# Five-layer transformer with mixed attention kinds, adaptive modulation and gated feed-forward

A Trainium2 kernel in raw Bass, and a series of changes to it. Each change is traced through the code, then its result is given.

The kernel runs five layers over 256 tokens of width 1024, with attention of kind swa, gla, fox, swa and b2, each followed by a gated feed-forward. Sync streams weight units into six raw slots; the scalar engine rounds each into whi, and the vector or GPSIMD engine subtracts to get wlo, so the tensor engine can form each product from three partial products. Modulation vectors are accumulated by the vector engine from adar, transposed by the tensor engine into bank 2 and reduced back into MOD. Attention layers other than gla run as a pipelined list of jobs whose scores alternate between bank pairs 0-1 and 2-3. All engines run independently and are ordered only by explicit semaphore counts.

## The inputs

The reference program's inputs, by name, type and shape:

~~~text
x: float32 [1, 256, 1024]
c: float32 [1, 1024]
ada_w: float32 [4, 1024, 6144]
ada_b: float32 [4, 6144]
norm_gain: float32 [4, 2, 1024]
ffn_w_gu: float32 [4, 1024, 5632]
ffn_w_down: float32 [4, 2816, 1024]
swa_w_in: float32 [2, 1024, 1536]
swa_sinks: float32 [2, 16]
swa_w_o: float32 [2, 1024, 1024]
gla_w_in: float32 [1, 1024, 3088]
gla_w_gate_up: float32 [1, 16, 512]
gla_b_gate: float32 [1, 512]
gla_head_norm: float32 [1, 256]
gla_w_o: float32 [1, 1024, 1024]
fox_w_in: float32 [1, 1024, 3088]
fox_b_f: float32 [1, 16]
fox_w_o: float32 [1, 1024, 1024]
final_norm: float32 [1024]
c_2: float32 [1, 1024]
w_ada_2: float32 [1, 1024, 6144]
b_ada_2: float32 [1, 6144]
norm1_g_2: float32 [1, 1024]
w_in_2: float32 [1, 1024, 3072]
q_norm_a_2: float32 [1, 64]
k_norm_a_2: float32 [1, 64]
q_norm_b_2: float32 [1, 64]
k_norm_b_2: float32 [1, 64]
rel_bias_2: float32 [32, 12]
lambda_q1_2: float32 [1, 64]
lambda_k1_2: float32 [1, 64]
lambda_q2_2: float32 [1, 64]
lambda_k2_2: float32 [1, 64]
subln_g_2: float32 [1, 128]
w_out_2: float32 [1, 1024, 1024]
norm2_g_2: float32 [1, 1024]
w_up_2: float32 [1, 1024, 5632]
conv_w_2: float32 [1, 3, 5632]
conv_b_2: float32 [1, 5632]
w_down_2: float32 [1, 2816, 1024]
~~~

## The kernel

This version passes the check below. Parts that the changes do not touch are left out, as marked.

~~~python
from contextlib import ExitStack
import math
import numpy as np
import concourse.bass as bass
from concourse import mybir
F32 = mybir.dt.float32
F32R = mybir.dt.float32r
BF16 = mybir.dt.bfloat16
ACT = mybir.ActivationFunctionType
ALU = mybir.AluOpType
AXX = mybir.AxisListType.X
P = 128
D = 1024
S = 256
C = D // P
FF = 2816
STEPS = FF // 256
UC = 256
UNIT = 2048
RAW = 6
CV = 3
ADA_UNITS = 12
EPS = 1e-6
NEG = -1.0e30
HD = 64
DK = 128
TAU = 16.0
SUB = 16
CLAMP = 40.0 * TAU
LAMBDA_INIT = 0.8 - 0.6 * math.exp(0.0)
KINDS = ("swa", "gla", "fox", "swa", "b2")
IN_UNITS = {"swa": 6, "gla": 12, "fox": 12, "b2": 12}
OUT_UNITS = 4
FFN_UNITS = 3 * STEPS
# ... lines 35 to 40 left out
CST_AT, CST_N = columns([("cos", S), ("sin", S), ("perm", P), ("ident", P), ("ones", P), ("halves", P),
                         ("causal", S), ("window", S), ("chunk", 64), ("lncount", 2 * S), ("reset", S)])
PAR_AT, PAR_N = columns([("c", 16), ("ada_b", 48 * 5), ("gain", 8 * 11), ("conv", 16 * STEPS), ("qkn", 4),
                         ("subln", 1), ("bgate", 4), ("hnorm", 2), ("lam", 4), ("sinks", 32), ("bf", 1),
                         ("rel", 12), ("gateup", 512)])
class Plan:
    def __init__(self, kinds):
        self.kinds = kinds
        self.n = len(kinds)
# ... lines 50 to 81 left out
    def h_count(self, n):
        return 12 * n - (8 if self.final_norm is not None and n > self.final_norm else 0)
    def split_norm(self, n):
        return n - (self.final_norm is not None and n > self.final_norm)
# ... lines 86 to 94 left out
def program(nc, weights, ada, x_in, cst_in, par_in, w16_in, onehot_in, scratch, out, kinds=KINDS):
    plan = Plan(kinds)
    L = plan.n
    U = plan.units
    ctx = ExitStack()
    with ctx:
        def sb(name, shape, dt=F32):
            return ctx.enter_context(nc.sbuf_tensor(name, shape, dt))
        def sem(name):
            return ctx.enter_context(nc.semaphore(name))
# ... lines 105 to 109 left out
        X = sb("X", [P, C, S])
        XN = sb("XN", [P, C, S])
        hhi = sb("hhi", [P, C, S], F32R)
        hlo = sb("hlo", [P, C, S], F32R)
        QT = sb("QT", [P, 8, S])
        KT = sb("KT", [P, 8, S])
        SCR = sb("SCR", [P, 6, 512])
        ahi = sb("ahi", [P, 2, 512], F32R)
        alo = sb("alo", [P, 2, 512], F32R)
        CST = sb("CST", [P, CST_N])
        PAR = sb("PAR", [P, PAR_N])
        w16hi = sb("w16hi", [P, 2, P], F32R)
        w16lo = sb("w16lo", [P, 2, P], F32R)
        RB = sb("RB", [P, 2, S])
        MOD = sb("MOD", [P, 2, 48])
        AFF = sb("AFF", [P, 2, C])
        CC = sb("CC", [P, 16])
        NM = sb("NM", [P, 4, 2])
        SK = sb("SK", [P, 4, 2])
        DEN = sb("DEN", [P, 4, 2])
        RD = sb("RD", [P, 4, 2])
# ... lines 131 to 135 left out
        EL = sb("EL", [P, 16])
        zeros = sb("zeros", [16, 512], BF16)
        LC = sb("LC", [16, 3, S])
        V = XN[:].rearrange("p c s -> p (c s)").rearrange("p (t n) -> p t n", t=2)
        PS = ctx.enter_context(nc.psum_tensor("PS", [P, 8, 512], F32))
        bank = [PS[:, i, :] for i in range(8)]
        IB = [0, 1, 4, 5]
        def cst(name, n, a=0):
            return CST[:, CST_AT[name] + a:CST_AT[name] + a + n]
        def par(name, n, a=0):
            return PAR[:, PAR_AT[name] + a:PAR_AT[name] + a + n]
        ident, ones = cst("ident", P), cst("ones", P)
        def two(ap):
            return ap.rearrange("p (a b) -> p a b", a=2)
        def bc(ap, n):
            return ap.unsqueeze(1).to_broadcast([P, n, ap.shape[1]])
        par_in_s, cst_in_s, x_in_s, w16_in_s, oh_in_s = (sem(n) for n in ("par_loaded", "cst_loaded", "x_loaded", "w16_loaded", "onehot_loaded"))
# ... lines 153 to 220 left out
        def wait_split(eng, u, add_vec=0, add_pool=0):
            if plan.pool_unit[u]:
                eng.wait_ge(lo_pool, plan.pool_count[u] + add_pool)
            else:
                eng.wait_ge(lo_vec, plan.vec_count[u] + add_vec)
        def ada_col(a):
            return (a // ADA_UNITS) % 2, 4 * (a % ADA_UNITS)
        o_hi0 = {k: 8 * kinds.index(k) for k in kinds}
        GV = (["z"] + ["ls"] + [f"scan{h}" for h in range(4)] + ["qe", "dq", "dqc", "qf", "dk", "kd"]
# ... lines 230 to 232 left out
        GA = (["alow", "abs", "eneg", "ln1p", "el", "eb", "eq", "ek"] + [f"ef{h}" for h in range(4)]
              + sum([[f"sq{h}", f"ln{h}", f"rt{h}"] for h in range(4)], []))
        GP = ["alow", "gate", "kt0", "kt1"] + [f"at{h}" for h in range(4)] + [f"up{c}{h}" for c in range(3) for h in range(4)] + ["o"] + [f"sum{h}" for h in range(4)]
# ... lines 236 to 238 left out
        flat_scr = SCR[:].rearrange("p a b -> p (a b)")
        def heads(ap):
            return ap.rearrange("p (h s) -> p h s", h=4)
        G_TMP, G_B, G_QF = (heads(flat_scr[:, 1024 * i:1024 * i + 1024]) for i in range(3))
        G_QE, G_KD = heads(adar[:, 0, 0:1024]), heads(adar[:, 0, 1024:2048])
        G_KDT, G_ST = heads(adar[:, 1, 0:1024]), heads(adar[:, 1, 1024:2048])
        G_AT = acc[:, 0, :]
        def flat(ap):
            return ap.rearrange("p h s -> p (h s)")
        def g_kf(h):
            return flat(G_TMP if h % 2 else G_KD).rearrange("p (c b s) -> p c b s", c=4, b=4)
        def gla_act(act, root):
            def step(name, ins):
                assert GA[step.n] == name
                step.n += 1
                ins.then_inc(g_act, 1)
# ... lines 255 to 282 left out
            def out_hi(h):
                for e in range(2):
                    act.wait_ge(g_vec, gv[f"og{h}{e}"])
                    act.activation(hhi[:, 2 * h + e, :], SCR[:, 5, S * e:S * e + S], ACT.Copy).then_inc(o_hi, 1)
# ... lines 287 to 299 left out
            def step(name, ins):
                assert GV[step.n] == name
                step.n += 1
                ins.then_inc(g_vec, 1)
                v.wait_ge(g_vec, gv[name])
# ... lines 305 to 359 left out
            def step(name, ins):
                assert GP[step.n] == name
                step.n += 1
                ins.then_inc(g_pe, 1)
# ... lines 364 to 401 left out
                        step(f"up{c}{h}", m)
            step("o", m)
            for h in range(4):
                pe.wait_ge(g_act, ga[f"sq{h}"])
                for e in range(2):
                    m = pe.matmul(bank[h][:, 0:S], ones, SCR[:, h % 2, S * e:S * e + S], start=(e == 0), stop=(e == 1))
                step(f"sum{h}", m)
        block = ctx.enter_context(nc.Block())
        @block.sync
        def _(sp):
            def load_unit(u, add=0, more=0):
                s_ = u % RAW
                loop = not isinstance(add, int)
                src = weights[bass.ds(sp.snap(u + more) if loop else u, 1)].rearrange("a p n -> p (a n)")
                if u >= RAW:
                    if plan.pool_unit[u - RAW]:
                        need = plan.pool_count[u - RAW] + 2 * add
                        sp.wait_ge(lo_pool, sp.snap(need) if loop else need)
                    else:
                        need = plan.vec_count[u - RAW] + 4 * add
                        sp.wait_ge(lo_vec, sp.snap(need) if loop else need)
                if loop:
                    sp.nop()
                sp.dma_start(raw[:, s_, :], src).then_inc(raw_in[s_], 16)
            def load_ada(a):
                loop = not isinstance(a, int)
                for h in range(2):
                    src = ada[bass.ds(sp.snap(2 * a + h) if loop else 2 * a + h, 1)].rearrange("a p n -> p (a n)")
                    if loop or a:
                        need = 8 * (a - 1) + 4 * (h + 1)
                        sp.wait_ge(ada_acc, sp.snap(need) if loop else need)
                    if loop:
                        sp.nop()
                    sp.dma_start(adar[:, h, :], src).then_inc(ada_in[h], 16)
            sp.dma_start(PAR[:], par_in).then_inc(par_in_s, 16)
            load_ada(0)
            sp.dma_start(X[:], x_in).then_inc(x_in_s, 16)
            sp.dma_start(CST[:], cst_in).then_inc(cst_in_s, 16)
            sp.dma_start(SCR[:, 4, 0:2 * P], w16_in).then_inc(w16_in_s, 16)
            sp.dma_start(SCR[0:32, 5, :], onehot_in).then_inc(oh_in_s, 16)
            load_ada(1)
            load_ada(2)
            load_ada(3)
            for l, kind in enumerate(kinds):
                if l == 0:
                    for i in range(3):
# ... lines 448 to 465 left out
                if kind == "gla":
                    sp.wait_ge(g_vec, len(GV))
                with sp.Fori(0, 5) as i:
                    for st in range(2):
# ... lines 470 to 476 left out
            load_unit(U - 1)
            sp.wait_ge(x_ready, 8 * plan.norms)
            sp.dma_start(out, X[:]).then_inc(out_s, 16)
            sp.wait_ge(out_s, 16)
        @block.gpsimd
        def _(pool):
            def lo(u, add=0):
                if not plan.pool_unit[u]:
                    return
                pool.wait_ge(hi_done, u + 1 + 6 * add)
                pool.tensor_tensor(wlo[:, u % CV, :], raw[:, u % RAW, :], whi[:, u % CV, :].bitcast(F32), ALU.subtract).then_inc(lo_pool, 1)
            pool.wait_ge(cst_in_s, 16)
            if has_b2:
# ... lines 490 to 496 left out
            for l, kind in enumerate(kinds):
                for i in range(IN_UNITS[kind]):
                    lo(plan.uin[l] + i + 2)
                if kind == "b2":
                    def bias_load(g):
                        if g == 0:
                            for h in range(2):
                                pool.wait_ge(bias_out[h], 16 * 6)
                            pool.wait_ge(ada_acc, 8 * ADA_UNITS * L)
                        if g >= 2:
                            pool.wait_ge(bias_in[g % 2], 32 * (g // 2))
# ... lines 508 to 510 left out
                        for qt in range(2):
                            src = bass.AP(tensor=scratch.tensor, offset=h0 * P * 512 + P - 1 + P * (1 - qt),
                                          ap=[[511, P], [P * 512, nh], [1, S]])
                            dst = adar[:, g % 2, :].rearrange("p (h t s) -> p h t s", h=4, t=2)[:, 0:nh, qt, :]
                            pool.dma_start(dst, src).then_inc(bias_in[g % 2], 16)
                    def bias_mask(g):
                        pool.wait_ge(bias_in[g % 2], 32 * (g // 2 + 1))
                        for h in range(2):
                            t = adar[:, g % 2, h * 512:h * 512 + 512]
                            pool.tensor_tensor(t, t, cst("lncount", 512), ALU.add).then_inc(bias_add, 1)
# ... lines 521 to 523 left out
                for it in range(len(jobs[l]) + 1):
# ... lines 525 to 529 left out
                    if j >= 0:
                        g, qt, nk, diff = jobs[l][j]
                        if not diff:
                            J = job0[l] + j
                            pool.wait_ge(att_den, J + 1)
                            t = two(SCR[:, J % 3, :])[:, :, 0:nk]
                            pool.tensor_tensor(t, t, RD[:, J % 4, :].unsqueeze(2).to_broadcast([P, 2, nk]), ALU.mult).then_inc(p_norm, 1)
                for i in range(OUT_UNITS):
                    lo(plan.uout[l] + i + 2)
# ... lines 539 to 541 left out
                def act_lo(s_, add=0):
                    pool.wait_ge(ahi_done, STEPS * l + s_ + 1 + 2 * add)
                    pool.tensor_tensor(alo[:, s_ % 2, :], SCR[:, 3, :], ahi[:, s_ % 2, :].bitcast(F32), ALU.subtract).then_inc(alo_done, 1)
# ... lines 545 to 553 left out
        def _(act):
            n_link = [0]
            def link(ins):
                n_link[0] += 1
                ins.then_inc(act_link, 1)
                act.wait_ge(act_link, n_link[0])
            def hi(u, add=0):
                act.wait_ge(raw_in[u % RAW], 16 * (u // RAW + 1) + 16 * add)
                if u >= CV:
                    act.wait_ge(pe_unit, u - CV + 1 + 6 * add)
                act.activation(whi[:, u % CV, :], raw[:, u % RAW, :], ACT.Copy).then_inc(hi_done, 1)
            def softmax_set():
                act.preload_act_table_set("natural_log_exp_and_others")
            def root(dst_log, dst, src, width, eps=epsb):
                link(act.activation(dst_log, src, ACT.Ln, scale=1.0 / width, bias=eps[:]))
                return act.activation(dst, dst_log, ACT.Exp, scale=-0.5)
            def norm(n):
# ... lines 571 to 576 left out
                act.wait_ge(norm_sum, n + 1)
                root(RB[:, 0, :], RB[:, 1, :], bank[3][:, 0:S], D).then_inc(norm_r, 1)
                if n != plan.final_norm:
                    m = plan.split_norm(n)
# ... lines 581 to 588 left out
            if has_b2:
# ... lines 590 to 594 left out
                act.wait_ge(pro_pe, 13)
                act.activation(lam[:, 2:4], bank[7][:, 0:2], ACT.Exp).then_inc(pro_act, 1)
                for h in range(2):
                    act.wait_ge(bias_out[h], 16 * 6)
# ... lines 599 to 601 left out
            for l, kind in enumerate(kinds):
# ... lines 603 to 608 left out
                def aux_copy(i):
# ... lines 610 to 613 left out
                    src = bank[IB[i % 4]][:]
                    act.activation(SCR[:, a % 2, :], src, ACT.Copy if kind == "swa" else ACT.Square).then_inc(aux_in if kind == "b2" else ev_act, 1)
                def aux_root(i):
                    a = aux0[l] + aux.index(i)
                    act.wait_ge(aux_pe, a + 1)
                    if a > aux0[l]:
                        act.wait_ge(aux_roots, a - aux0[l])
                    root(SCR[:, 2, :], SCR[:, 3 + a % 2, :], bank[6 + a % 2][:], HD).then_inc(aux_roots, 1)
                for i in range(IN_UNITS[kind]):
                    hi(u0 + i + 2)
                    if i in aux:
                        aux_copy(i)
                    else:
# ... lines 627 to 639 left out
                        else:
                            if i < 8:
                                dst, fn, sc = (QT if i < 4 else KT)[:, 2 * (i % 4):2 * (i % 4) + 2, :], ACT.Copy, 1.0
                            else:
                                dst, fn, sc = V[:, :, UC * (i - 8):UC * (i - 7)], ACT.Copy, 1.0
                        act.activation(dst, two(src), fn, scale=sc).then_inc(ev_act, 1)
                    if kind == "b2" and i - 1 in aux:
                        aux_root(i - 1)
# ... lines 648 to 659 left out
                for it in range(n + 5):
                    if it < n:
                        J = j0 + it
# ... lines 663 to 672 left out
                    if 0 <= j < n:
                        J = j0 + j
                        g, qt, nk, diff = jobs[l][j]
                        act.wait_ge(pt_ready, J + 1)
                        if J >= 2:
                            act.wait_ge(pv_done, J - 1)
                        w = (1 if diff else 2) * nk
                        act.activation(pt[J % 2][:, 0:w], bank[4 + J % 2][:, 0:w], ACT.Copy).then_inc(pt_read, 1)
                    j = it - 3
                    if 0 <= j < n and j % 2 == 1:
                        g, qt, nk, diff = jobs[l][j]
                        if not diff:
                            act.wait_ge(pv_done, j0 + j + 1)
                            act.activation(hhi[:, g, :], bank[6 + g % 2][:, 0:S], ACT.Copy).then_inc(o_hi, 1)
                        else:
                            k = g - 4
                            act.wait_ge(pv_done, j0 + j + 1)
                            act.activation(SCR[:, 5, 0:S], bank[6 + g % 2][:, 0:S], ACT.Square).then_inc(d_sq, 1)
                            act.wait_ge(d_sum, k + 1)
                            root(RB[:, 0, :], RB[:, 1, :], bank[6 + g % 2][:, S:2 * S], P, epsd).then_inc(d_root, 1)
                            act.wait_ge(d_o, k + 1)
                            act.activation(hhi[:, g, :], SCR[:, 5, S:2 * S], ACT.Copy).then_inc(o_hi, 1)
                for i in range(OUT_UNITS):
                    hi(plan.uout[l] + i + 2)
                norm(plan.norm[l] + 1)
                f = plan.uffn[l]
                def ffn_gate(s_, add=0):
                    first = isinstance(add, int)
                    if kind == "b2":
                        for h in range(2):
                            act.wait_ge(pe_unit, (f if s_ == 0 else f + 2 + 3 * (s_ - 1)) + h + 1 + 6 * add)
                            if not (first and s_ == 0):
                                act.wait_ge(a32_done, STEPS * l + s_ + 2 * add)
                            for t in range(2):
# ... lines 707 to 713 left out
                    else:
# ... lines 715 to 717 left out
                        src = bank[0][:]
                    act.activation(SCR[:, 2, :], src, ACT.Silu).then_inc(sg_done, 1)
                def ffn_hi(s_, add=0):
                    act.wait_ge(a32_done, STEPS * l + s_ + 1 + 2 * add)
                    act.activation(ahi[:, s_ % 2, :], SCR[:, 3, :], ACT.Copy).then_inc(ahi_done, 1)
# ... lines 723 to 737 left out
        def _(v):
            n_link = [0]
            def link(ins):
                n_link[0] += 1
                ins.then_inc(vec_link, 1)
                v.wait_ge(vec_link, n_link[0])
            def lo(u, add=0):
                if plan.pool_unit[u]:
                    return
                v.wait_ge(hi_done, u + 1 + 6 * add)
                v.tensor_tensor(wlo[:, u % CV, :], raw[:, u % RAW, :], whi[:, u % CV, :].bitcast(F32), ALU.subtract).then_inc(lo_vec, 1)
            def ada_sum(a, h, par_, blk, first=False):
                v.wait_ge(ada_in[h], 16 * a + 16)
                dst = acc[:, par_, :]
                for k in range(4):
                    w = adar[:, h, 512 * k:512 * k + 512]
                    cc = CC[:, 8 * blk + 4 * h + k:8 * blk + 4 * h + k + 1]
                    if h == 0 and k == 0:
                        if not first:
                            v.wait_ge(ada_t, a - 1)
                        v.tensor_scalar(dst, w, cc, None, ALU.mult).then_inc(ada_acc, 1)
                    else:
                        v.wait_ge(ada_acc, 8 * a + 4 * h + k)
                        v.scalar_tensor_tensor(out=dst, in0=w, scalar=cc, in1=dst, op0=ALU.mult, op1=ALU.add).then_inc(ada_acc, 1)
            def ada_reduce(a, lp, col, bias_col):
                v.wait_ge(ada_t, a + 1)
                m = MOD[:, lp, bass.ds(col, 4)]
                v.tensor_reduce(m, bank[2][:].rearrange("p (a b) -> p a b", b=P), AXX, ALU.add).then_inc(ada_mod, 1)
                v.wait_ge(ada_mod, 2 * a + 1)
                v.tensor_tensor(m, m, PAR[:, bass.ds(PAR_AT["ada_b"] + bias_col, 4)], ALU.add).then_inc(ada_mod, 1)
            def blk_of(l):
                return 1 if kinds[l] == "b2" else 0
            def ada_all(a):
                l = a // ADA_UNITS
                for h in range(2):
                    ada_sum(a, h, a % 2, blk_of(l), first=a < 2)
            def ada_read(a):
                l, j = divmod(a, ADA_UNITS)
                ada_reduce(a, l % 2, 4 * j, 48 * l + 4 * j)
            def affine(l, which):
                v.wait_ge(ada_mod, 2 * (ADA_UNITS * l + (3 if which == 0 else 9)) + 2)
                sc = MOD[:, l % 2, 8 + 24 * which:16 + 24 * which]
                v.scalar_tensor_tensor(out=AFF[:, which, :], in0=sc, scalar=1.0, in1=par("gain", 8, 8 * plan.norm[l] + 8 * which),
                                       op0=ALU.add, op1=ALU.mult).then_inc(aff_s, 1)
                v.wait_ge(aff_s, 2 * l + which + 1)
            def norm(n, l=None, which=0):
                v.wait_ge(norm_r, n + 1)
                c = plan.h_count(n)
                def lows(q):
                    m = plan.split_norm(n)
                    v.wait_ge(norm_hi, 4 * m + q + 1)
                    v.tensor_tensor(hlo[:, 2 * q:2 * q + 2, :], XN[:, 2 * q:2 * q + 2, :], hhi[:, 2 * q:2 * q + 2, :].bitcast(F32), ALU.subtract).then_inc(norm_lo, 1)
                for q in range(4):
                    s_ = slice(2 * q, 2 * q + 2)
                    v.tensor_tensor(XN[:, s_, :], X[:, s_, :], bc(RB[:, 1, :], 2), ALU.mult).then_inc(norm_h, 1)
                    c += 1
                    v.wait_ge(norm_h, c)
# ... lines 795 to 811 left out
            lq = par("lam", 4).rearrange("p (a b) -> p a b", b=2)
            v.tensor_tensor(lam[:, 0:2], lq[:, :, 0], lq[:, :, 1], ALU.mult).then_inc(pro_vec, 1)
            v.wait_ge(pro_act, 2)
            v.tensor_tensor(w16lo[:].rearrange("p a b -> p (a b)"), SCR[:, 4, 0:2 * P], w16hi[:].rearrange("p a b -> p (a b)").bitcast(F32), ALU.subtract).then_inc(pro_vec, 1)
# ... lines 816 to 832 left out
            for l, kind in enumerate(kinds):
# ... lines 834 to 841 left out
                def aux_read(i):
                    k = aux.index(i)
                    a = aux0[l] + k
                    if kind == "swa":
                        rt = SCR[:, a % 2, :]
                        s_, n_ = reads[l, i]
                        v.wait_ge(s_, n_)
                        link(v.tensor_tensor(two(SCR[:, 2, :]), two(rt), bc(cst("cos", S), 2), ALU.mult))
                        v.wait_ge(aux_pe, a + 1)
                        link(v.tensor_tensor(two(SCR[:, 3, :]), two(bank[6 + a % 2][:]), bc(cst("sin", S), 2), ALU.mult))
                        if i < 4:
                            v.tensor_tensor(QT[:, 2 * i:2 * i + 2, :], two(SCR[:, 2, :]), two(SCR[:, 3, :]), ALU.add).then_inc(aux_done, 1)
                        else:
                            for kv in range(4):
                                src = slice(64 * (kv % 2), 64 * (kv % 2) + 64)
                                for half in range(2):
                                    e = v.tensor_tensor(KT[64 * half:64 * half + 64, kv, :], two(SCR[:, 2, :])[src, kv // 2, :],
                                                        two(SCR[:, 3, :])[src, kv // 2, :], ALU.add)
                            e.then_inc(aux_done, 1)
                        v.wait_ge(aux_done, a + 1)
                    else:
                        v.wait_ge(aux_roots, a - aux0[l] + 1)
                        dst = QT if i in (0, 1, 6, 7) else KT
                        t0 = {0: 0, 1: 2, 2: 0, 3: 2, 6: 4, 7: 6, 8: 4, 9: 6}[i]
                        gcol = (0 if i in (0, 1) else 1 if i in (2, 3) else 2 if i in (6, 7) else 3)
                        v.scalar_tensor_tensor(out=dst[:, t0:t0 + 2, :].rearrange("p a b -> p (a b)"), in0=bank[IB[i % 4]][:], scalar=par("qkn", 1, gcol),
                                               in1=SCR[:, 3 + a % 2, :], op0=ALU.mult, op1=ALU.mult).then_inc(aux_done, 1)
                        v.wait_ge(aux_done, a + 1)
                for i in range(IN_UNITS[kind]):
                    lo(u0 + i + 2)
                    if l == 0 and i < 6:
                        ada_all(4 + i)
                        if i >= 1:
                            ada_read(4 + i - 1)
                    if l == 0 and i == 5:
                        for a in (10, 11):
                            ada_read(a - 1)
                            ada_all(a)
                        ada_read(11)
                    if l > 0 and i == 2:
                        ada_all(ADA_UNITS * l + 11)
                    if l > 0 and i == 4:
                        ada_read(ADA_UNITS * l + 11)
                    if i - 1 in aux:
                        aux_read(i - 1)
                if kind == "fox":
                    v.wait_ge(small_pe, 1)
                    v.tensor_scalar(LC[:, 0, :], bank[2][0:16, 0:S], par("bf", 1)[0:16], None, ALU.add).then_inc(lc_done, 1)
                    v.wait_ge(lc_act, 1)
                    link(v.scalar_tensor_tensor(out=LC[:, 0, :], in0=LC[:, 0, :], scalar=0.0, in1=LC[:, 1, :], op0=ALU.min, op1=ALU.subtract))
                    link(v.tensor_tensor_scan(LC[:, 1, :], ones[0:16, 0:1].to_broadcast([16, S]), LC[:, 0, :], 0.0, ALU.mult, ALU.add))
                    v.tensor_scalar(LC[:, 2, :], LC[:, 1, :], -8.0, None, ALU.mult)
                    v.tensor_scalar(LC[:, 0, :], LC[:, 1, :], 8.0, None, ALU.mult).then_inc(lc_done, 1)
                if kind == "gla":
                    gla_vec(v)
                n = len(jobs[l])
                j0 = job0[l]
                for it in range(n + 5):
                    if it < n:
                        J = j0 + it
                        g, qt, nk, diff = jobs[l][it]
                        v.wait_ge(s_ready, J + 1)
                        if it >= 3:
                            v.wait_ge(pt_ready, J - 2)
                        t = two(SCR[:, J % 3, :])[:, :, 0:nk]
                        if kind == "b2":
                            if diff:
                                v.wait_ge(bias_in[g % 2], 32 * (g // 2 + 1))
                                mask = bc(adar[:, g % 2, S * qt:S * qt + S], 2)
                            else:
                                v.wait_ge(bias_add, 2 * (g + 1))
                                mask = adar[:, g % 2, 0:1024].rearrange("p (h t s) -> p h t s", h=2, t=2)[:, :, qt, :]
                        elif kind == "swa" and qt == 1:
                            mask = bc(cst("window", S), 2)
                        elif qt == 1:
                            mask = bc(cst("causal", S), 2)
                        else:
                            mask = bc(cst("causal", P, P), 2)
                        v.scalar_tensor_tensor(out=t, in0=PS[:, 2 * (J % 2):2 * (J % 2) + 2, 0:nk], scalar=HD ** -0.5, in1=mask,
                                               op0=ALU.mult, op1=ALU.add).then_inc(s_masked, 1)
                        v.wait_ge(s_masked, J + 1)
                        nm = NM[:, J % 4, :]
                        mx = v.tensor_reduce(nm, t, AXX, ALU.max, negate=True)
                        if kind == "swa":
                            link(mx)
                            k = 16 * kinds[:l].count("swa") + 2 * g
                            link(v.tensor_tensor(nm, nm, nsink[:, k:k + 2], ALU.min))
                            v.tensor_tensor(SK[:, J % 4, :], nm, par("sinks", 2, k), ALU.add).then_inc(st_max, 1)
                        else:
                            mx.then_inc(st_max, 1)
                    j = it - 1
                    if 0 <= j < n:
                        J = j0 + j
                        g, qt, nk, diff = jobs[l][j]
                        v.wait_ge(att_exp, J + 1)
                        den, rd = DEN[:, J % 4, :], RD[:, J % 4, :]
                        if kind == "swa":
                            link(v.tensor_tensor(den, den, SK[:, J % 4, :], ALU.add))
                        if not diff:
                            v.reciprocal(rd, den).then_inc(att_den, 1)
                        else:
                            link(v.reciprocal(rd, den))
                            t = two(SCR[:, J % 3, :])
                            link(v.tensor_tensor(rd, rd, lam[:, 6:8], ALU.mult))
                            link(v.tensor_scalar(t[:, 0, :], t[:, 0, :], rd[:, 0:1], None, ALU.mult))
                            v.scalar_tensor_tensor(out=t[:, 0, :], in0=t[:, 1, :], scalar=rd[:, 1:2], in1=t[:, 0, :], op0=ALU.mult, op1=ALU.add).then_inc(p_comb, 1)
                            v.wait_ge(p_comb, comb_of[l, j])
                    j = it - 3
                    if 0 <= j < n and j % 2 == 1:
                        g, qt, nk, diff = jobs[l][j]
                        o = 8 * l + g
                        if not diff:
                            v.wait_ge(o_hi, o + 1)
                            v.tensor_tensor(hlo[:, g, :], bank[6 + g % 2][:, 0:S], hhi[:, g, :].bitcast(F32), ALU.subtract).then_inc(o_lo, 1)
                        else:
                            k = g - 4
                            v.wait_ge(d_root, k + 1)
                            if k:
                                v.wait_ge(o_lo, o)
# ... lines 961 to 966 left out
                for i in range(OUT_UNITS):
                    lo(plan.uout[l] + i + 2)
                    v.wait_ge(pe_unit, plan.uout[l] + i + 1)
                    if i == 0:
                        v.wait_ge(ada_mod, 2 * (ADA_UNITS * l + 5) + 2)
                    for t in range(2):
                        k = 2 * i + t
# ... lines 974 to 980 left out
                def ffn_act(s_, add=0):
                    if kind == "b2":
                        for h in range(2):
# ... lines 984 to 987 left out
                            for tap in range(2):
                                for t in range(2):
# ... lines 990 to 992 left out
                                    if tap:
                                        v.wait_ge(cv_vec, base + 1 + t)
                                    v.scalar_tensor_tensor(out=dst, in0=src, scalar=PAR[:, bass.ds(w, 1)], in1=dst, op0=ALU.mult, op1=ALU.add).then_inc(cv_vec, 1)
                        v.wait_ge(cv_vec, 8 * s_ + 8 + 16 * add)
                        val = SCR[:, 1, :]
# ... lines 998 to 1030 left out
        def _(pe):
            def split_product(o, w, h, first, last):
                for n_, (a, b) in enumerate(((0, 0), (0, 1), (1, 0))):
                    m = pe.matmul(o, w(a), h(b), start=first and n_ == 0, stop=last and n_ == 2, skip_group_check=True)
                return m
            def unit_ready(u, add=0):
                wait_split(pe, u, 4 * add, 2 * add)
            hs = (hhi, hlo)
            ws = (whi, wlo)
            acts = (ahi, alo)
            def project(u, b, token_major=False, before=None):
                unit_ready(u)
                for t in range(2):
# ... lines 1044 to 1060 left out
            def norm_parts(m):
                def before(c):
                    if c % 2 == 0:
                        pe.wait_ge(norm_lo, 4 * m + c // 2 + 1)
                return before
            def ada_turn(a, par_, first=False):
                pe.wait_ge(ada_acc, 8 * a + 8)
                if not first:
                    pe.wait_ge(ada_mod, 2 * a)
                for k in range(4):
                    m = pe.transpose(bank[2][:, P * k:P * k + P], acc[:, par_, P * k:P * k + P], ident)
                m.then_inc(ada_t, 1)
            pe.wait_ge(cst_in_s, 16)
            if has_b2:
# ... lines 1075 to 1080 left out
                pe.wait_ge(pro_vec, 2)
                pe.matmul(bank[7][:, 0:2], ones, lam[:, 0:2], start=True, stop=True).then_inc(pro_pe, 1)
            for a in range(4):
                ada_turn(a, a % 2, first=a == 0)
            for l, kind in enumerate(kinds):
# ... lines 1086 to 1090 left out
                def aux_product(i):
                    a = aux0[l] + aux.index(i)
                    if kind == "swa":
                        s_, n_ = reads[l, i]
                        pe.wait_ge(s_, n_)
                        w = cst("perm", P)
                    else:
                        pe.wait_ge(aux_in, a - aux0[l] + 1)
                        w = cst("halves", P)
                    if a >= 2:
                        pe.wait_ge(aux_done, a - 1)
                    pe.matmul(bank[6 + a % 2][:], w, SCR[:, a % 2, :], start=True, stop=True).then_inc(aux_pe, 1)
                token = {"swa": (5,), "gla": (4, 5, 6, 7), "fox": (8, 9, 10, 11), "b2": (4, 5, 10, 11)}[kind]
                before = norm_parts(plan.split_norm(plan.norm[l]))
                for i in range(IN_UNITS[kind]):
                    if i >= 4:
                        s_, n_ = reads[l, i - 4]
                        if s_ is ev_vec:
                            pe.wait_ge(aux_done, aux0[l] + aux.index(i - 4) + 1)
                        else:
                            pe.wait_ge(s_, n_)
                    project(u0 + i, IB[i % 4], i in token, before if i == 0 else None)
                    if i - 1 in aux:
                        aux_product(i - 1)
                    if l == 0 and i < 6:
                        ada_turn(4 + i, i % 2)
                    if l == 0 and i == 5:
                        ada_turn(10, 0)
                        ada_turn(11, 1)
                    if l > 0 and i == 3:
                        ada_turn(ADA_UNITS * l + 11, 1)
                def narrow(w):
                    pe.wait_ge(ada_mod, 2 * (ADA_UNITS * l + 12))
                    for c in range(C):
                        m = split_product(bank[2][0:16, 0:S], lambda a: (w16hi, w16lo)[a][:, w, 16 * c:16 * c + 16], lambda x: hs[x][:, c, :], c == 0, c == C - 1)
                    return m
                ea, ev = reads_end[l]
                pe.wait_ge(ev_act, ea)
                if aux:
                    pe.wait_ge(aux_done, aux0[l] + len(aux))
                if jobs[l]:
                    pe.wait_ge(ada_mod, 2 * ADA_UNITS * (l + 1))
                if kind == "fox":
                    narrow(1).then_inc(small_pe, 1)
                    pe.wait_ge(lc_done, 2)
                if kind == "gla":
                    gla_pe(pe, narrow)
                n = len(jobs[l])
                j0 = job0[l]
                for it in range(n + 5):
                    if it < n:
                        J = j0 + it
                        g, qt, nk, diff = jobs[l][it]
                        if it >= 2:
                            pe.wait_ge(s_masked, J - 1)
# ... lines 1146 to 1156 left out
                    if 0 <= j < n:
                        J = j0 + j
# ... lines 1159 to 1171 left out
                    if 0 <= j < n:
                        J = j0 + j
# ... lines 1174 to 1190 left out
                for i in range(OUT_UNITS):
                    project(plan.uout[l] + i, IB[i], False, (lambda c: pe.wait_ge(o_lo, 8 * l + c + 1)) if i == 0 else None)
                sum_squares(plan.norm[l] + 1)
                f = plan.uffn[l]
# ... lines 1195 to 1204 left out
                def bank_free(s_, b, add):
                    if kind == "b2":
                        pe.wait_ge(cv_vec, 8 * (s_ - 1) + 4 * b + 4 + 16 * add)
                    else:
                        pe.wait_ge(sg_done if b == 0 else a32_done, STEPS * l + s_ + 2 * add)
# ... lines 1210 to 1234 left out
def t5_bucket(rel):
    n = np.abs(rel)
    nf = np.maximum(n, 1).astype(np.float32)
    large = 8 + (np.log(nf / np.float32(8)) / np.float32(math.log(2048 / 8)) * np.float32(8)).astype(np.int32)
    return np.where(rel > 0, 16, 0) + np.where(n < 8, n, np.minimum(large, 15))
def constants():
    t = np.arange(S)
    p = np.arange(P)
    out = np.zeros((P, CST_N), np.float32)
    def put(name, a):
        out[:, CST_AT[name]:CST_AT[name] + a.shape[1]] = a
    inv = np.float32(1.0) / (np.float32(150000.0) ** (np.arange(0, HD, 2, dtype=np.float32) / np.float32(HD)))
    ang = inv[p % 32][:, None] * t.astype(np.float32)[None, :]
    put("cos", np.cos(ang))
    put("sin", np.sin(ang) * np.where(p % 64 < 32, -1.0, 1.0)[:, None])
    put("perm", (p[:, None] == (p ^ 32)[None, :]) * 1.0)
    put("ident", np.eye(P))
    put("ones", np.ones((P, P)))
    put("halves", (p[:, None] // 64 == p[None, :] // 64) * 1.0)
    put("causal", np.where(t[None, :] <= p[:, None] + P, 0.0, NEG))
    diff = p[:, None] - t[None, :] + P
    put("window", np.where((diff >= 0) & (diff < P), 0.0, NEG))
    put("chunk", (p[:, None] % 64 <= np.arange(64)[None, :]) * 1.0)
    q = p[:, None, None] + P * np.arange(2)[None, :, None]
    rel = t[None, None, :] - q
    count = sum(((rel % d == 0) & (np.abs(rel) <= 64 * d)).astype(np.int32) for d in (1, 4, 16))
    put("lncount", np.where(count > 0, np.log(np.maximum(count, 1)), NEG).reshape(P, 2 * S))
    put("reset", np.broadcast_to((t % 64 != 0) * 1.0, (P, S)))
    onehot = np.zeros((32, 512), np.float32)
    onehot[t5_bucket(np.arange(511) - 255), np.arange(511)] = 1.0
    return out, onehot
def pack(i, kinds, source):
    def cols(w, a, n):
        return w[:, a:a + n].reshape(C, P, n).transpose(1, 0, 2).reshape(P, C * n)
    def column(vec):
        return vec.reshape(-1, P).T
    units, ada, ada_b, gains = [], [], [], []
    for kind, src in zip(kinds, source):
        if kind == "b2":
            w_in, w_o, w_gu, w_d = i["w_in_2"][0], i["w_out_2"][0], i["w_up_2"][0], i["w_down_2"][0]
            aw, ab, gate0, val0 = i["w_ada_2"][0], i["b_ada_2"][0], FF, 0
            gains += [i["final_norm"], i["norm1_g_2"][0], i["norm2_g_2"][0]]
        else:
            j = src // 3
            w_in, w_o = {"swa": (i["swa_w_in"], i["swa_w_o"]), "gla": (i["gla_w_in"], i["gla_w_o"]), "fox": (i["fox_w_in"], i["fox_w_o"])}[kind]
            w_in, w_o, w_gu, w_d = w_in[j], w_o[j], i["ffn_w_gu"][src], i["ffn_w_down"][src]
            aw, ab, gate0, val0 = i["ada_w"][src], i["ada_b"][src], 0, FF
            gains += [i["norm_gain"][src, 0], i["norm_gain"][src, 1]]
        units += [cols(w_in, UC * n, UC) for n in range(IN_UNITS[kind])]
        units += [cols(w_o, UC * n, UC) for n in range(OUT_UNITS)]
        def down(s):
            return w_d[256 * s:256 * s + 256].reshape(2, P, D).transpose(1, 0, 2).reshape(P, 2 * D)
        for s in range(STEPS):
            units += [cols(w_gu, gate0 + 256 * s, UC), cols(w_gu, val0 + 256 * s, UC)]
            if s:
                units.append(down(s - 1))
        units.append(down(STEPS - 1))
        for n in range(ADA_UNITS):
            a = cols(aw, 512 * n, 512)
            ada += [a[:, :UNIT], a[:, UNIT:]]
        ada_b.append(column(ab))
    units.append(np.zeros((P, UNIT), np.float32))
    par = np.zeros((P, PAR_N), np.float32)
    def put(name, a, rows=P):
        par[:rows, PAR_AT[name]:PAR_AT[name] + a.shape[1]] = a
    put("c", np.concatenate([column(i["c"][0]), column(i["c_2"][0])], 1))
    put("ada_b", np.concatenate(ada_b, 1))
    put("gain", np.concatenate([column(g) for g in gains], 1))
    taps = np.concatenate([i["conv_w_2"][0], i["conv_b_2"]], 0).reshape(4, 2, STEPS, 2, P)[:, ::-1]
    put("conv", taps.transpose(4, 2, 1, 3, 0).reshape(P, 16 * STEPS))
    put("qkn", np.stack([np.concatenate([i[n][0]] * 2) for n in ("q_norm_a_2", "k_norm_a_2", "q_norm_b_2", "k_norm_b_2")], 1))
    put("subln", i["subln_g_2"][0][:, None])
    put("bgate", column(i["gla_b_gate"][0]))
    put("hnorm", column(i["gla_head_norm"][0]))
    put("lam", np.stack([i[n][0] for n in ("lambda_q1_2", "lambda_k1_2", "lambda_q2_2", "lambda_k2_2")], 1), HD)
    put("sinks", np.broadcast_to(i["swa_sinks"].reshape(1, 32), (P, 32)))
    put("bf", i["fox_b_f"][0][:, None], 16)
    put("rel", i["rel_bias_2"], 32)
    put("gateup", i["gla_w_gate_up"][0], 16)
    w16 = np.concatenate([cols(i["gla_w_in"][0], 3072, 16), cols(i["fox_w_in"][0], 3072, 16)], 1)
    x = i["x"][0].T.reshape(C, P, S).transpose(1, 0, 2)
    return {k: np.ascontiguousarray(a) for k, a in {
        "weights": np.stack(units), "ada": np.stack(ada), "x_in": x, "par_in": par, "w16_in": w16}.items()}
def launch(inputs, kinds=KINDS, source=(0, 1, 2, 3, 4)):
    import concourse.bacc as bacc
    arrays = pack({k: np.asarray(a) for k, a in inputs.items()}, kinds, source)
    arrays["cst_in"], arrays["onehot_in"] = constants()
    nc = bacc.Bacc("TRN2", target_bir_lowering=False, num_devices=1)
    aps = {k: nc.dram_tensor(k, a.shape, F32, kind="ExternalInput").ap() for k, a in arrays.items()}
    scratch = nc.dram_tensor("bias_rows", (12, P, 512), F32, kind="Internal").ap()
    out = nc.dram_tensor("out_x", (P, C, S), F32, kind="ExternalOutput").ap()
    program(nc, aps["weights"], aps["ada"], aps["x_in"], aps["cst_in"], aps["par_in"], aps["w16_in"], aps["onehot_in"], scratch, out, kinds=kinds)
    return nc, arrays
def kernel(**inputs):
    from concourse.bass_utils import run_bass_kernel_spmd
    nc, arrays = launch(inputs)
    r = run_bass_kernel_spmd(nc, [arrays], core_ids=[0])
    y = r.results[0]["out_x"].reshape(P, C, S).transpose(1, 0, 2).reshape(D, S)
    return np.ascontiguousarray(y.T).reshape(1, S, D)
~~~

## The check

Each version is built for the chip and then run in the instruction-level simulator with its race detector on. The run must end, and the outputs must be finite and agree with the reference within bounds. A version can fail by a data race (a PSUM bank conflict among them), a semaphore race, a deadlock, NaN or inf, wrong values, a read of memory that it has not written, or a refusal by the build. The simulator fills memory that was never written with NaN and refuses most reads of bytes that still belong to an earlier tile.

## Change 1, to the kernel above

~~~diff
--- before.py
+++ after.py
@@ -1114,11 +1114,11 @@
                         aux_product(i - 1)
                     if l == 0 and i < 6:
                         ada_turn(4 + i, i % 2)
-                    if l == 0 and i == 5:
-                        ada_turn(10, 0)
-                        ada_turn(11, 1)
                     if l > 0 and i == 3:
                         ada_turn(ADA_UNITS * l + 11, 1)
+                if l == 0:
+                    ada_turn(10, 0)
+                    ada_turn(11, 1)
                 def narrow(w):
                     pe.wait_ge(ada_mod, 2 * (ADA_UNITS * l + 12))
                     for c in range(C):
@@ -1128,8 +1128,6 @@
                 pe.wait_ge(ev_act, ea)
                 if aux:
                     pe.wait_ge(aux_done, aux0[l] + len(aux))
-                if jobs[l]:
-                    pe.wait_ge(ada_mod, 2 * ADA_UNITS * (l + 1))
                 if kind == "fox":
                     narrow(1).then_inc(small_pe, 1)
                     pe.wait_ge(lc_done, 2)
~~~

The tensor engine's ada_turn(10, 0) and ada_turn(11, 1) move from the i == 5 pass to just after the input-unit loop of layer 0, and the wait on ada_mod before the attention jobs is removed. Two things are to be checked: whether ada_turn(10, 0) keeps its order after ada_turn(9, 1), and whether every ada_reduce has read bank[2] before a score matmul writes it.

`kinds[0]` is "swa" and `IN_UNITS["swa"]` is 6, so i == 5 is the last pass. In it pe issues `ada_turn(4 + i, i % 2)`, which is ada_turn(9, 1), then turns 10 and 11; the only later statement is guarded by `l > 0`. After the loop the two calls stand at the same point of pe's stream, and turn 10 still waits for `ada_mod` to reach 20, the second increment of ada_reduce 9.

The masking reads `PS[:, 2 * (J % 2):2 * (J % 2) + 2, 0:nk]`, so odd jobs use bank 2. In layer 0, v runs `ada_read(11)` before aux_read(4), and `v.wait_ge(ada_mod, 2 * a + 1)` holds v until the reduce of bank[2] has finished. pe still waits for the last `aux_done`. In layers 3 and 4, ada_read at i == 4 likewise precedes the last aux_read.

fox runs narrow(1), which opens with `pe.wait_ge(ada_mod, 2 * (ADA_UNITS * l + 12))`, the removed value; gla_pe is handed the same narrow. Each reduce is over before scores enter bank 2.

Verdict: it passes the check.

Result: the version passed the check.

## Change 2, to the kernel above

~~~diff
--- before.py
+++ after.py
@@ -884,6 +884,11 @@
                         ada_read(ADA_UNITS * l + 11)
                     if i - 1 in aux:
                         aux_read(i - 1)
+                if l == 0:
+                    for a in (10, 11):
+                        ada_read(a - 1)
+                        ada_all(a)
+                    ada_read(11)
                 if kind == "fox":
                     v.wait_ge(small_pe, 1)
                     v.tensor_scalar(LC[:, 0, :], bank[2][0:16, 0:S], par("bf", 1)[0:16], None, ALU.add).then_inc(lc_done, 1)
@@ -917,7 +922,7 @@
                             mask = bc(cst("causal", S), 2)
                         else:
                             mask = bc(cst("causal", P, P), 2)
-                        v.scalar_tensor_tensor(out=t, in0=PS[:, 2 * (J % 2):2 * (J % 2) + 2, 0:nk], scalar=HD ** -0.5, in1=mask,
+                        v.scalar_tensor_tensor(out=t, in0=two(bank[J % 2][:])[:, :, 0:nk], scalar=HD ** -0.5, in1=mask,
                                                op0=ALU.mult, op1=ALU.add).then_inc(s_masked, 1)
                         v.wait_ge(s_masked, J + 1)
                         nm = NM[:, J % 4, :]
@@ -942,7 +947,7 @@
                         else:
                             link(v.reciprocal(rd, den))
                             t = two(SCR[:, J % 3, :])
-                            link(v.tensor_tensor(rd, rd, lam[:, 6:8], ALU.mult))
+                            v.tensor_scalar(rd[:, 1:2], rd[:, 1:2], lam[:, 5:6], None, ALU.mult)
                             link(v.tensor_scalar(t[:, 0, :], t[:, 0, :], rd[:, 0:1], None, ALU.mult))
                             v.scalar_tensor_tensor(out=t[:, 0, :], in0=t[:, 1, :], scalar=rd[:, 1:2], in1=t[:, 0, :], op0=ALU.mult, op1=ALU.add).then_inc(p_comb, 1)
                             v.wait_ge(p_comb, comb_of[l, j])
~~~

For layer 0 the vector engine gains ada_read and ada_all calls after the input loop; the masking reads scores from two(bank[J % 2][:]), and only rd[:, 1:2] is scaled, by lam[:, 5:6]. Two things are to be checked: whether ada_acc and ada_mod receive exactly the increments their waits count, and whether the masking reads the columns where pe wrote job J's scores.

The block under `if l == 0 and i == 5:` stays in the loop, so after layer 0's input units v has handled ada units 0 to 11: `ada_acc` stands at 96 and `ada_mod` at 24. The added block repeats ada_read for 9, 10 and 11 and ada_all for 10 and 11. That is 6 more increments of ada_mod and 16 of ada_acc which no wait counts.

pe passes `pe.wait_ge(ada_mod, 2 * ADA_UNITS * (l + 1))` at 24 and its `aux_done` wait at the last aux_read, both reached before the added block. Jobs 0 and 1 skip the s_masked wait (`if it >= 2`), and job 1 uses banks 2 and 3. Before its tensor_reduce, which reads bank[2], the repeated ada_read(9) waits only for `ada_t` at 10, already passed. Nothing orders that read against job 1's score matmul, so DVE and PE race on bank 2.

The masking is a second fault: `two(bank[J % 2][:])` seeks both heads in one bank, while the unchanged scores fill a pair. It stands later in v's stream.

Verdict: it fails with a data race.

Result: the version failed with a data race.

~~~text
PsumBankConflict: PSUM bank conflict (core 0): DVE READ(PS) and the earlier PE WRITE(PS) both use PSUM bank 2, partitions 0-31, and nothing orders them: the earlier instruction is PE instruction #365 and engine DVE is only synchronized with PE instructions through #362. Two engines may not access one 2048-byte PSUM bank within the same 32-partition quadrant at the same time, reads included and whether or not their bytes overlap (here partitions 0-127 on PE and 0-127 on DVE): the bank is one single-ported RAM per partition and the hardware does not arbitrate. On trn2 the NEFF runs to completion and NRT reports TRAINIUM_NC_ERROR_TYPE_PSUM_COLLISION (NRT_EXEC_COMPLETED_WITH_ERR, code 1004), a colliding read can return corrupted data and a colliding Activation or DVE write is mostly dropped; measured for every pairing of a PE write, an Activation read or write and a DVE read or write in one block, clean across quadrants and across banks. Order the two with a semaphore wait, or put them on different banks. (neuron-cc's scheduler fences such pairs, in a pass concourse does not run; Tile serializes the accesses to each PSUM bank.)
[cut]
~~~

## Change 3, to the kernel above

~~~diff
--- before.py
+++ after.py
@@ -411,28 +411,18 @@
         def _(sp):
             def load_unit(u, add=0, more=0):
                 s_ = u % RAW
-                loop = not isinstance(add, int)
-                src = weights[bass.ds(sp.snap(u + more) if loop else u, 1)].rearrange("a p n -> p (a n)")
                 if u >= RAW:
-                    if plan.pool_unit[u - RAW]:
-                        need = plan.pool_count[u - RAW] + 2 * add
-                        sp.wait_ge(lo_pool, sp.snap(need) if loop else need)
+                    sp.wait_ge(raw_in[s_], 16 * (u // RAW) + 16 * add)
+                    wait_split(sp, u - RAW, 4 * add, 2 * add)
+                sp.dma_start(raw[:, s_, :], weights[bass.ds(u + more, 1)].rearrange("a p n -> p (a n)")).then_inc(raw_in[s_], 16)
+            def load_ada(a, add=0):
+                for h in range(2):
+                    if isinstance(a, int) and a == 0:
+                        pass
                     else:
-                        need = plan.vec_count[u - RAW] + 4 * add
-                        sp.wait_ge(lo_vec, sp.snap(need) if loop else need)
-                if loop:
-                    sp.nop()
-                sp.dma_start(raw[:, s_, :], src).then_inc(raw_in[s_], 16)
-            def load_ada(a):
-                loop = not isinstance(a, int)
-                for h in range(2):
-                    src = ada[bass.ds(sp.snap(2 * a + h) if loop else 2 * a + h, 1)].rearrange("a p n -> p (a n)")
-                    if loop or a:
-                        need = 8 * (a - 1) + 4 * (h + 1)
-                        sp.wait_ge(ada_acc, sp.snap(need) if loop else need)
-                    if loop:
-                        sp.nop()
-                    sp.dma_start(adar[:, h, :], src).then_inc(ada_in[h], 16)
+                        sp.wait_ge(ada_in[h], 16 * a)
+                        sp.wait_ge(ada_acc, 8 * (a - 1) + 4 * (h + 1))
+                    sp.dma_start(adar[:, h, :], ada[bass.ds(2 * a + h, 1)].rearrange("a p n -> p (a n)")).then_inc(ada_in[h], 16)
             sp.dma_start(PAR[:], par_in).then_inc(par_in_s, 16)
             load_ada(0)
             sp.dma_start(X[:], x_in).then_inc(x_in_s, 16)
~~~

The sync engine's load_unit and load_ada drop sp.snap and sp.nop, use loop expressions directly, and wait on raw_in[s_] or ada_in[h] for the preceding load before each reload. Two things are to be checked: whether the addresses and wait values built from the Fori index are right in every iteration, and whether each new raw_in and ada_in threshold equals the increments of the loads already issued.

In load_unit `u` is an int, and the Fori index enters through `add` and `more`. `wait_split(sp, u - RAW, 4 * add, 2 * add)` gives vec_count + 4 * add or pool_count + 2 * add, the values `need` held. pe's unit_ready already hands such expressions to wait_ge without snap; they are lowered to register operations. The rows `u + more` and `2 * a + h` are the ones snapped before, and the dropped nop moved no data.

Slot `u % RAW` has taken u // 6 loads before unit u, so raw_in[s_] is due 16 * (u // RAW). One iteration advances 6 units, as `u + 1 + 6 * add` shows, adding 16 per slot. The lo of unit u - RAW follows its hi, which waited for exactly this raw_in value, so the threshold is already met when the lo count passes.

For ada, loads 0 to a - 1 bring ada_in[h] to 16 * a. ada_sum(a - 1, h) waits for that same number before it raises `ada_acc` to 8 * (a - 1) + 4 * (h + 1). Both new waits are reachable and no buffer is reloaded early.

Verdict: it passes the check.

Result: the version passed the check.
